# A change to a kernel

A Trainium2 kernel in Tile. Each change is traced through the code before it is run; then its result is given, and at the end why.

## The inputs

From the reference program:

~~~python
D_MODEL = 1024
BATCH = 1
SEQ = 512
DEPTH = 1
GLA_HEADS = 4
GLA_DK = D_MODEL // 8
GLA_DV = D_MODEL // 4
GLA_RANK = 16
GLA_TAU = 16.0
GLA_CHUNK = 64
SWA_HEADS = 16
SWA_KV_HEADS = 2
SWA_HEAD_DIM = 64
SWA_WINDOW = 128
ROPE_DIM = SWA_HEAD_DIM // 4
ROPE_THETA = 500000.0
D_FF = -((-8 * D_MODEL) // (3 * 256)) * 256
GLA_QK = GLA_HEADS * GLA_DK
GLA_V = GLA_HEADS * GLA_DV
SWA_Q = SWA_HEADS * SWA_HEAD_DIM
SWA_KV = SWA_KV_HEADS * SWA_HEAD_DIM
SPLIT_SIZES = (GLA_QK, GLA_QK, GLA_V, GLA_V, GLA_RANK, SWA_Q, SWA_KV, SWA_KV, D_MODEL, D_MODEL)
D_IN = sum(SPLIT_SIZES)
SPLIT_POINTS = tuple(int(s) for s in np.cumsum(SPLIT_SIZES)[:-1])
DEEPNORM_ALPHA = (2.0 * DEPTH) ** 0.25
DEEPNORM_BETA = (8.0 * DEPTH) ** -0.25
LN_EPS = 1e-5
RMS_EPS = 1e-6
kernel_name = 'hybrid_gla_swa_sink_gated_deepnorm'
_drawn_inputs = setup_inputs
def setup_inputs(seed: int = 0) -> dict:
    key = jax.random.key(seed)
    ks = jax.random.split(key, 18)
    f32 = jnp.float32
    L = DEPTH
    def nrm(k, shape, fan_in, scale=1.0):
        return jax.random.normal(k, shape, f32) * (scale * fan_in ** -0.5)
    def gain(k, shape):
        return 1.0 + 0.02 * jax.random.normal(k, shape, f32)
    def bias(k, shape, s=0.02):
        return s * jax.random.normal(k, shape, f32)
    x = jax.random.normal(ks[0], (BATCH, SEQ, D_MODEL), f32)
    offset = jax.random.randint(ks[1], (BATCH, 1), 0, 1024, dtype=jnp.int32)
    positions = offset + jnp.arange(SEQ, dtype=jnp.int32)[None, :]
    return {
        'x': x,
        'positions': positions,
        'w_in': nrm(ks[2], (L, D_MODEL, D_IN), D_MODEL),
        'w_decay_up': nrm(ks[3], (L, GLA_RANK, GLA_QK), GLA_RANK),
        'b_decay': bias(ks[4], (L, GLA_QK), 0.1),
        'gla_norm_g': gain(ks[5], (L, GLA_DV)),
        'w_branch_a': nrm(ks[6], (L, GLA_V, D_MODEL), GLA_V),
        'w_branch_b': nrm(ks[7], (L, SWA_Q, D_MODEL), SWA_Q),
        'sinks': 0.5 * jax.random.normal(ks[8], (L, SWA_HEADS), f32),
        'w_out': nrm(ks[9], (L, D_MODEL, D_MODEL), D_MODEL, DEEPNORM_BETA),
        'ln1_g': gain(ks[10], (L, D_MODEL)),
        'ln1_b': bias(ks[11], (L, D_MODEL)),
        'w_ffn_gate': nrm(ks[12], (L, D_MODEL, D_FF), D_MODEL),
        'w_ffn_up': nrm(ks[13], (L, D_MODEL, D_FF), D_MODEL),
        'w_ffn_down': nrm(ks[14], (L, D_FF, D_MODEL), D_FF, DEEPNORM_BETA),
        'ln2_g': gain(ks[15], (L, D_MODEL)),
        'ln2_b': bias(ks[16], (L, D_MODEL)),
    }
def setup_inputs(seed=0):
    import zlib
    import numpy as np
    out = dict(_drawn_inputs(seed))
    spreads = {}
    factors = {'w_decay_up': 3.239,
     'b_decay': 7.814,
     'gla_norm_g': 22.529,
     'sinks': 200.0,
     'ln1_g': 2.799,
     'ln1_b': 2.708,
     'ln2_g': 23.417,
     'ln2_b': 23.384,
     'w_branch_b': 3.981}
    for name, (base, spread) in spreads.items():
        noise = np.random.default_rng([zlib.crc32(name.encode()), seed]).standard_normal(out[name].shape)
        drawn = base * np.exp(spread * noise) if base else spread * noise
        out[name] = __import__('jax').numpy.asarray(drawn.astype(out[name].dtype))
    for name, factor in factors.items():
        out[name] = (out[name] * factor).astype(out[name].dtype)
    return out
~~~

## The kernel

This version passes the check below.

~~~python
import math
from contextlib import ExitStack, nullcontext
import concourse.bass as bass
import concourse.tile as tile
from concourse import mybir
from concourse.masks import make_identity
from concourse._compat import with_exitstack
F32 = mybir.dt.float32
F32R = mybir.dt.float32r
I32 = mybir.dt.int32
AF = mybir.ActivationFunctionType
ALU = mybir.AluOpType
AX = mybir.AxisListType
P = 128
T = 512
D = 1024
NK = D // P
NT = T // P
FF = 2816
NF = FF // P
RANK = 16
DK = 128
DV = 256
HD = 64
ALPHA = 2.0 ** 0.25
LN_EPS = 1e-5
RMS_EPS = 1e-6
TAU = 16.0
NEG = -3.0e38
C_QA, C_KA, C_VA, C_RA, C_DL = 0, 512, 1024, 2048, 3072
C_QB, C_KB, C_GA, C_GB = 3088, 4112, 4368, 5392
@with_exitstack
def tile_decoder_layer(
    ctx: ExitStack,
    tc: tile.TileContext,
    x: bass.AP,
    positions: bass.AP,
    w_in: bass.AP,
    w_decay_up: bass.AP,
    b_decay: bass.AP,
    gla_norm_g: bass.AP,
    w_branch_a: bass.AP,
    w_branch_b: bass.AP,
    sinks: bass.AP,
    w_out: bass.AP,
    ln1_g: bass.AP,
    ln1_b: bass.AP,
    w_ffn_gate: bass.AP,
    w_ffn_up: bass.AP,
    w_ffn_down: bass.AP,
    ln2_g: bass.AP,
    ln2_b: bass.AP,
    rope: bass.AP,
    out: bass.AP,
):
    nc = tc.nc
    PE, ACT, DVE, POOL = nc.tensor, nc.scalar, nc.vector, nc.gpsimd
    const = ctx.enter_context(tc.tile_pool(name="const", bufs=1))
    pool = ctx.enter_context(tc.tile_pool(name="pool", bufs=1))
    small = ctx.enter_context(tc.tile_pool(name="small", bufs=6))
    psum = ctx.enter_context(tc.tile_pool(name="psum", bufs=4, space=bass.MemoryType.PSUM))
    def big(name):
        return pool.tile([P, NK, T], F32R, tag="big", name=name, bufs=2)
    def hold(name, dt=F32):
        return pool.tile([P, 512], dt, tag="hold", name=name, bufs=44)
    def scratch(name, dt=F32):
        return pool.tile([P, 512], dt, tag="scratch", name=name, bufs=12)
    def stat(name, n):
        return small.tile([P, n], F32, tag=f"st{n}", name=name)
    def ps_mm(name):
        return psum.tile([P, 512], F32, tag="mm", name=name)
    def ps_at(name):
        return psum.tile([P, 512], F32, tag="at", name=name)
    xv, ov = x[0], out[0]
    wi = w_in[0]
    def cols(w, c0, n=256):
        v = w.rearrange("(k p) c -> p k c", p=P)
        return [v[:, k : k + 1024 // n, c0 : c0 + n] for k in range(0, NK, 1024 // n)]
    def rows(w, k0, nk, c0):
        v = w.rearrange("(k p) c -> p k c", p=P)
        return [v[:, k : k + 2, c0 : c0 + 512] for k in range(k0, k0 + nk, 2)]
    units = []
    index = {}
    def plan(key, srcs):
        index[key] = (len(units), len(srcs), srcs[0].shape[2])
        for s in srcs:
            units.append((key, s))
    plan("kv", cols(wi, C_KB))
    for j in range(2):
        plan(("qb", j), cols(wi, C_QB + 256 * j))
    plan(("va", 0), rows(wi, 0, NK, C_VA))
    for j in range(2, 4):
        plan(("qb", j), cols(wi, C_QB + 256 * j))
    plan(("va", 1), rows(wi, 0, NK, C_VA + 512))
    for j in range(2):
        plan(("ka", j), cols(wi, C_KA + 256 * j))
    for j in range(2):
        plan(("qa", j), cols(wi, C_QA + 256 * j))
    for j in range(4):
        plan(("r", j), cols(wi, C_RA + 256 * j))
    for j in range(4):
        plan(("gb", j), cols(wi, C_GB + 256 * j))
    for j in range(4):
        plan(("bb", j), cols(w_branch_b[0], 256 * j))
    for j in range(4):
        plan(("ga", j), cols(wi, C_GA + 256 * j))
    for j in range(4):
        plan(("ba", j), cols(w_branch_a[0], 256 * j))
    for j in range(2):
        plan(("wo", j), rows(w_out[0], 0, NK, 512 * j))
    for j in range(NF // 2):
        plan(("fg", j), cols(w_ffn_gate[0], 256 * j))
        plan(("fu", j), cols(w_ffn_up[0], 256 * j))
    for j in range(2):
        plan(("dn", j), rows(w_ffn_down[0], 0, NF, 512 * j))
    ahead = [3]
    NRAW = 3
    raws, ready = [], []
    def fetch_to(n):
        while len(raws) < min(n, len(units)):
            i = len(raws)
            src = units[i][1]
            raw = pool.tile([P, 1024], F32, tag="raw", name=f"raw{i}", bufs=NRAW)
            nc.sync.dma_start(raw.rearrange("p (a b) -> p a b", b=src.shape[2]), src)
            raws.append(raw)
    def prep_to(n):
        while len(ready) < min(n, len(units)):
            i = len(ready)
            fetch_to(i + 1)
            raw = raws[i]
            if units[i][0] == ("wo", 1):
                parts = [(hold(f"wh{i}_{n}", F32R), hold(f"wl{i}_{n}", F32R), raw[:, 512 * n : 512 * n + 512])
                         for n in range(2)]
            else:
                parts = [(pool.tile([P, 1024], F32R, tag="wh", name=f"wh{i}", bufs=5),
                          pool.tile([P, 1024], F32R, tag="wl", name=f"wl{i}", bufs=5), raw)]
            for wh, wl, src in parts:
                ACT.copy(wh, src)
                DVE.tensor_tensor(wl, src, wh.bitcast(F32), ALU.subtract)
            ready.append([p[0:2] for p in parts])
            fetch_to(i + NRAW)
    def weight(key, k, c0, n):
        first, cnt, width = index[key]
        per = 1024 // width
        i = first + k // per
        prep_to(i + 1 + ahead[0])
        c0 += (k % per) * width
        size = 1024 // len(ready[i])
        wh, wl = ready[i][c0 // size]
        return wh[:, c0 % size : c0 % size + n], wl[:, c0 % size : c0 % size + n]
    ident = const.tile([P, P], F32, tag="ident", name="ident")
    make_identity(nc, ident)
    wd = [hold(f"wd{i}", F32R) for i in range(2)]
    for i in range(2):
        POOL.memset(wd[i].bitcast(F32), 0.0)
    mask = const.tile([P, 2, P], F32, tag="mask", name="mask")
    POOL.memset(mask, 0.0)
    POOL.affine_select(out=mask[:, 0, :], in_=mask[:, 0, :], compare_op=ALU.is_gt, fill=NEG,
                       base=0, pattern=[[1, P]], channel_multiplier=-1)
    POOL.affine_select(out=mask[:, 1, :], in_=mask[:, 1, :], compare_op=ALU.is_ge, fill=NEG,
                       base=0, pattern=[[-1, P]], channel_multiplier=1)
    ones = hold("ones")
    POOL.memset(ones, 1.0)
    POOL.memset(ones.rearrange("p (c t) -> p c t", t=P)[:, :, 0:1], 0.0)
    eps = const.tile([P, 1], F32, tag="eps", name="eps")
    POOL.memset(eps, LN_EPS)
    bdec = const.tile([P, 4], F32, tag="bdec", name="bdec")
    gng = const.tile([P, 2], F32, tag="gng", name="gng")
    sink = const.tile([P, 16], F32, tag="sink", name="sink")
    ropec = const.tile([P, 2], F32, tag="ropec", name="ropec")
    xh, xl = big("xh"), big("xl")
    def split_evac(src, dh, dl):
        a = ACT.copy(dh, src)
        d = DVE.tensor_tensor(dl, src, dh.bitcast(F32), ALU.subtract)
        return a, d
    def transpose_in(src, t, dh, dl, tag):
        ts = slice(t * P, (t + 1) * P)
        for kg in range(2):
            pt = ps_at(f"pt_{tag}{t}_{kg}")
            for kk in range(4):
                PE.transpose(pt[:, kk * P : (kk + 1) * P], src[kg][:, kk * P : (kk + 1) * P], ident)
            ks_ = slice(4 * kg, 4 * kg + 4)
            done = split_evac(pt.rearrange("p (k t) -> p k t", t=P), dh[:, ks_, ts], dl[:, ks_, ts])
        return done
    def load_x(t):
        xr = [scratch(f"x{t}_{i}") for i in range(2)]
        for i in range(2):
            nc.sync.dma_start(xr[i], xv[t * P : (t + 1) * P, i * 512 : (i + 1) * 512])
        return xr
    def feat_tile(ps, key, m, dh, dl, n0=0, n1=T, low_last=False):
        steps = []
        for k in range(NK):
            h, l = weight(key, k, m * P, P)
            steps += [(0, k, h, dh), (0, k, h, dl), (1, k, l, dh)]
        if low_last:
            steps.sort(key=lambda s: s[0])
        for i, (_, k, w, d) in enumerate(steps):
            PE.matmul(ps[:, n0:n1], w, d[k][:, n0:n1] if isinstance(d, list) else d[:, k, n0:n1],
                      start=i == 0, stop=i == 3 * NK - 1)
    nc.scalar.preload_act_table(AF.Sin)
    xr = [load_x(0), load_x(1)]
    fetch_to(2)
    xr += [load_x(2), load_x(3)]
    wraw = scratch("wlow").rearrange("p (k c) -> p k c", k=16)
    nc.sync.dma_start(wraw[:, 0:NK, 0:16], wi[:, C_DL : C_DL + RANK].rearrange("(k p) c -> p k c", p=P))
    fetch_to(3)
    nc.sync.dma_start(ropec, rope)
    posi = scratch("posi", I32)
    nc.sync.dma_start(posi, positions.broadcast_to([P, T]))
    ur = scratch("upraw")
    for i in range(6):
        nc.gpsimd.dma_start(ur[16 * i : 16 * i + 16], w_decay_up[0])
    nc.gpsimd.dma_start(bdec, b_decay[0].rearrange("(h p) -> p h", p=P))
    nc.gpsimd.dma_start(sink, sinks.broadcast_to([P, 16]))
    nc.gpsimd.dma_start(gng, gla_norm_g[0].rearrange("(h p) -> p h", p=P))
    pk, pv, pd = ps_mm("pk"), ps_mm("pv"), ps_mm("pd")
    def low_rank_in(n0, n1):
        for k in range(NK):
            w = wd[k // 4][:, (k % 4) * P : (k % 4 + 1) * P]
            PE.matmul(pd[:, n0:n1], w, xh[:, k, n0:n1], start=k == 0, stop=False)
            PE.matmul(pd[:, n0:n1], w, xl[:, k, n0:n1], start=False, stop=k == NK - 1)
    ahead[0] = 0
    transpose_in(xr[0], 0, xh, xl, "x")
    transpose_in(xr[1], 1, xh, xl, "x")
    prep_to(2)
    feat_tile(pk, "kv", 0, xh, xl, 0, 256, low_last=True)
    feat_tile(pv, "kv", 1, xh, xl, 0, 256, low_last=True)
    for i in range(2):
        w = wd[i].rearrange("p (k c) -> p k c", k=4)
        wr = wraw[:, 4 * i : 4 * i + 4, 0:16]
        ACT.copy(w[:, :, 0:16], wr)
        DVE.tensor_tensor(w[:, :, 16:32], wr, w[:, :, 0:16].bitcast(F32), ALU.subtract)
    transpose_in(xr[2], 2, xh, xl, "x")
    act_last, dve_last = transpose_in(xr[3], 3, xh, xl, "x")
    low_rank_in(0, 256)
    feat_tile(pk, "kv", 0, xh, xl, 256, T)
    ahead[0] = 3
    with tc.issue_after(act_last.ins), tc.issue_after(dve_last.ins):
        prep_to(5)
    feat_tile(pv, "kv", 1, xh, xl, 256, T)
    low_rank_in(256, T)
    rcos, rsin = hold("rcos"), hold("rsin")
    ang, turns = scratch("ang"), scratch("turns")
    magic = 1.5 * 2.0 ** 23
    c1, c2 = 6.25, 0.03125
    c3 = math.floor((2 * math.pi - c1 - c2) * 2 ** 17) / 2 ** 17
    c4 = 2 * math.pi - c1 - c2 - c3
    PI = 3.1415925
    with tc.issue_after(dve_last.ins):
        DVE.tensor_copy(ang, posi)
        DVE.tensor_scalar(ang, ang, ropec[:, 0:1], None, ALU.mult)
        DVE.tensor_scalar(turns, ang, 1.0 / (2 * math.pi), magic, ALU.mult, ALU.add)
        DVE.tensor_scalar(turns, turns, -magic, None, ALU.add)
        for c in (c1, c2, c3, c4):
            DVE.scalar_tensor_tensor(ang, turns, -c, ang, ALU.mult, ALU.add)
        DVE.tensor_scalar(rsin, ang, PI, -PI, ALU.min, ALU.max)
        ACT.activation(rsin, rsin, AF.Sin)
        DVE.tensor_scalar(rsin, rsin, ropec[:, 1:2], None, ALU.mult)
        DVE.tensor_scalar(turns, ang, math.pi / 2, -2 * math.pi, ALU.is_gt, ALU.mult)
        DVE.scalar_tensor_tensor(rcos, ang, math.pi / 2, turns, ALU.add, ALU.add)
        DVE.tensor_scalar(rcos, rcos, PI, -PI, ALU.min, ALU.max)
        ACT.activation(rcos, rcos, AF.Sin)
    swap = [*range(8, 16), *range(0, 8), *range(16, 32)]
    def rotate(ps, name, scale):
        qs = scratch(f"{name}s")
        ACT.mul(qs, ps, scale)
        sh = scratch(f"{name}h")
        DVE.stream_shuffle(sh, qs, swap)
        POOL.tensor_tensor(qs, qs, rcos, ALU.mult)
        POOL.tensor_tensor(sh, sh, rsin, ALU.mult)
        DVE.tensor_tensor(qs, qs, sh, ALU.add)
        return qs
    LO, HI = slice(0, HD), slice(HD, P)
    kph = [hold(f"kph{i}", F32R) for i in range(2)]
    kpl = [hold(f"kpl{i}", F32R) for i in range(2)]
    vtok = hold("vtok")
    kr = rotate(pk, "kr", 1.0)
    for kv, own, oth in ((0, LO, HI), (1, HI, LO)):
        ACT.copy(kph[kv][own], kr[own])
        ACT.copy(kph[kv][oth], kr[own])
        DVE.tensor_tensor(kpl[kv][own], kr[own], kph[kv][own].bitcast(F32), ALU.subtract)
        DVE.tensor_tensor(kpl[kv][oth], kr[own], kph[kv][own].bitcast(F32), ALU.subtract)
    vf = scratch("vf")
    ACT.copy(vf, pv)
    def transpose_v():
        pvt = ps_at("pvt")
        for b in range(NT):
            PE.transpose(pvt[:, b * P : (b + 1) * P], vf[:, b * P : (b + 1) * P], ident)
        ACT.copy(vtok, pvt)
    qp = []
    def swa_query(j, m):
        pq = ps_mm(f"pq{j}_{m}")
        feat_tile(pq, ("qb", j), m, xh, xl)
        qr = rotate(pq, f"qr{j}_{m}", 0.125)
        for own, oth in ((LO, HI), (HI, LO)):
            t = hold(f"qp{len(qp)}", F32R)
            ACT.copy(t[own], qr[own])
            DVE.tensor_tensor(t[oth], qr[own], t[own].bitcast(F32), ALU.subtract)
            qp.append(t)
    obh, obl = [], []
    def swa_scores(g, b):
        kv = g // 2
        nb = 1 if b == 0 else 2
        nk = nb * P
        k0 = (b + 1 - nb) * P
        if b == 0:
            for a in range(2):
                obh.append(hold(f"obh{2 * g + a}", F32R))
                obl.append(hold(f"obl{2 * g + a}", F32R))
        mk = mask.rearrange("p a k -> p (a k)")[:, (2 - nb) * P :]
        hp = 4 // nb
        mx = stat(f"mx{g}_{b}", 4)
        sk = sink[:, 4 * g : 4 * g + 4]
        S = []
        for h0 in range(0, 4, hp):
            pt = ps_at(f"sc{g}_{b}_{h0}").rearrange("p (h k) -> p h k", h=hp)
            st = scratch(f"S{g}_{b}_{h0}").rearrange("p (h k) -> p h k", h=hp)
            for h in range(hp):
                q = qp[4 * g + h0 + h][:, b * P : (b + 1) * P]
                PE.matmul(pt[:, h, :], q, kph[kv][:, k0 : k0 + nk], start=True, stop=False)
                PE.matmul(pt[:, h, :], q, kpl[kv][:, k0 : k0 + nk], start=False, stop=True)
            for h in range(hp):
                S.append(st[:, h, :])
                DVE.tensor_tensor_reduce(st[:, h, :], pt[:, h, :], mk, 1.0, sk[:, h0 + h : h0 + h + 1],
                                         ALU.add, ALU.max, mx[:, h0 + h : h0 + h + 1])
        nm = stat(f"nm{g}_{b}", 4)
        DVE.tensor_scalar(nm, mx, -1.0, None, ALU.mult)
        es = stat(f"es{g}_{b}", 4)
        DVE.tensor_tensor(es, sk, mx, ALU.subtract)
        den = stat(f"den{g}_{b}", 4)
        for h in range(4):
            ACT.activation(S[h], S[h], AF.Exp, bias=nm[:, h : h + 1], accum_out=den[:, h : h + 1])
        ACT.activation(es, es, AF.Exp)
        DVE.tensor_tensor(den, den, es, ALU.add)
        DVE.reciprocal(den, den)
        for h in range(4):
            DVE.tensor_scalar(S[h], S[h], den[:, h : h + 1], None, ALU.mult)
        return S, nb
    def swa_values(g, b, S, nb):
        kv = g // 2
        PT = []
        for n in range(nb):
            pt = ps_at(f"pp{g}_{b}_{n}")
            for h in range(4):
                PE.transpose(pt[:, h * P : (h + 1) * P], S[h][:, n * P : (n + 1) * P], ident)
            d = scratch(f"PT{g}_{b}_{n}")
            if n == 0:
                ACT.copy(d, pt)
            else:
                DVE.tensor_copy(d, pt)
            PT.append(d.rearrange("p (h q) -> p h q", h=4))
        po = ps_at(f"po{g}_{b}").rearrange("p (a q) -> p a q", q=P)
        for n in range(nb):
            for par in range(2):
                blk = b + 1 - nb + n
                PE.matmul(po[par * HD : (par + 1) * HD, 0:2, :],
                          vtok[:, blk * P + kv * HD : blk * P + (kv + 1) * HD],
                          PT[n][:, par::2, :], start=n == 0, stop=n == nb - 1)
        bs = slice(b * P, (b + 1) * P)
        for a in range(2):
            split_evac(po[:, a, :], obh[2 * g + a][:, bs], obl[2 * g + a][:, bs])
    va = [[None] * 2 for c in range(NT)]
    def gla_values(j):
        for c in range(NT):
            va[c][j] = hold(f"va{c}_{j}")
        pa = [ps_mm(f"pva{j}_{c}") for c in range(NT)]
        for k in range(NK):
            h, l = weight(("va", j), k, 0, 512)
            for c in range(NT):
                cs = slice(c * P, (c + 1) * P)
                for i, (d, w) in enumerate(((xh, h), (xl, h), (xh, l))):
                    PE.matmul(pa[c], d[:, k, cs], w, start=k == 0 and i == 0, stop=k == NK - 1 and i == 2)
            if k == NK - 1:
                for c in range(NT):
                    ACT.copy(va[c][j], pa[c])
            if k % 2:
                yield
    def low_rank():
        ds_ = hold("dstack", F32R)
        ACT.copy(ds_[0:32], pd[0:32])
        ACT.copy(ds_[64:96], pd[0:32])
        DVE.tensor_tensor(ds_[32:64], pd[0:32], ds_[0:32].bitcast(F32), ALU.subtract)
        us = hold("upstack", F32R)
        ACT.copy(us[0:96], ur[0:96])
        DVE.tensor_tensor(us[64:96], ur[64:96], us[64:96].bitcast(F32), ALU.subtract)
        return ds_, us
    ks, qs, fdec, kt = [None] * 4, [None] * 4, [None] * 4, [None] * 4
    def decay(h, ds_, us):
        pz = ps_at(f"pz{h}")
        PE.matmul(pz, us[0:96, h * P : (h + 1) * P], ds_[0:96], start=True, stop=True)
        bd = bdec[:, h : h + 1]
        e, zm = scratch(f"e{h}"), scratch(f"zm{h}")
        ACT.activation(e, pz, AF.Abs, bias=bd)
        DVE.tensor_scalar(zm, pz, bd, 0.0, ALU.add, ALU.min)
        ACT.activation(e, e, AF.Exp, scale=-1.0)
        ACT.activation(e, e, AF.Ln, bias=1.0)
        POOL.tensor_tensor(zm, zm, e, ALU.subtract)
        DVE.tensor_tensor_scan(e, ones, zm, 0.0, ALU.mult, ALU.add)
        ev = e.rearrange("p (c t) -> p c t", t=P)
        mid, last = ev[:, :, 63:64], ev[:, :, 127:128]
        f = stat(f"f{h}", 4)
        DVE.tensor_tensor(f.unsqueeze(2), last, mid, ALU.subtract)
        DVE.tensor_tensor(f[:, 0:3].unsqueeze(2), f[:, 0:3].unsqueeze(2), mid[:, 1:4], ALU.add)
        fd = const.tile([P, 4], F32, tag=f"fd{h}", name=f"fd{h}")
        ACT.activation(fd, f, AF.Exp, scale=1.0 / TAU)
        fdec[h] = fd
        POOL.tensor_tensor(zm.rearrange("p (c t) -> p c t", t=P), ev, mid.broadcast_to([P, 4, P]), ALU.subtract)
        ks[h], qs[h] = hold(f"ks{h}"), hold(f"qs{h}")
        ACT.activation(ks[h], zm, AF.Exp, scale=-1.0 / TAU)
        ACT.activation(qs[h], zm, AF.Exp, scale=1.0 / TAU)
    def gla_key(h):
        ps = ps_mm(f"pka{h}")
        feat_tile(ps, ("ka", h // 2), h % 2, xh, xl)
        DVE.tensor_tensor(ks[h], ps, ks[h], ALU.mult)
    def gla_query(h):
        ps = ps_mm(f"pqa{h}")
        feat_tile(ps, ("qa", h // 2), h % 2, xh, xl)
        DVE.scalar_tensor_tensor(qs[h], ps, DK ** -0.5, qs[h], ALU.mult, ALU.mult)
    oah, oal = [None] * NK, [None] * NK
    rs = [None] * NK
    sc, orow = [None] * 4, [None] * 4
    ss = const.tile([P, 4, NT], F32, tag="ss", name="ss")
    def silu_r(i):
        ps = ps_mm(f"pr{i}")
        feat_tile(ps, ("r", i // 2), i % 2, xh, xl)
        rs[i] = hold(f"rs{i}")
        ACT.activation(rs[i], ps, AF.Sigmoid)
        DVE.tensor_tensor(rs[i], ps, rs[i], ALU.mult)
    def refine(y, v, w):
        DVE.reciprocal(y, y)
        if y.shape[1] == 1:
            DVE.tensor_scalar(w, v, y, y, ALU.mult, ALU.mult)
        else:
            DVE.tensor_tensor(w, y, y, ALU.mult)
            DVE.tensor_tensor(w, w, v, ALU.mult)
        DVE.tensor_scalar(w, w, -0.5, 1.5, ALU.mult, ALU.add)
        return DVE.tensor_tensor(y, y, w, ALU.mult)
    St = [[None] * NT for h in range(4)]
    vs = [None] * 4
    def pair(name, new=scratch):
        return new(f"{name}h", F32R), new(f"{name}l", F32R)
    def split(src, name):
        h, l = pair(name)
        split_evac(src, h, l)
        return h, l
    def product(out_, lhs, rhs, start, stop):
        for n, (i, j) in enumerate(((0, 0), (1, 0), (0, 1))):
            PE.matmul(out_, lhs[i], rhs[j], start=start and n == 0, stop=stop and n == 2)
    def part(hl, c, n):
        return [t[:, c * n : (c + 1) * n] for t in hl]
    def value(h, c):
        return part(vs[h][c // 2], c % 2, DV)
    def gla_pairs(h):
        pt = ps_at(f"gs{h}")
        for c in range(NT):
            cs = slice(c * P, (c + 1) * P)
            PE.matmul(pt[:, cs], ks[h][:, cs], qs[h][:, cs], start=True, stop=True)
        raw_ = hold(f"gsc{h}")
        ACT.copy(raw_, pt)
        rv = raw_.rearrange("p (c t) -> p c t", t=P)
        POOL.affine_select(out=rv, in_=rv, compare_op=ALU.is_ge, fill=0.0, base=0,
                           pattern=[[0, NT], [1, P]], channel_multiplier=-1)
        pk_ = ps_at(f"pkt{h}")
        for c in range(NT):
            PE.transpose(pk_[:, c * P : (c + 1) * P], ks[h][:, c * P : (c + 1) * P], ident)
        kt[h] = split(pk_, f"kt{h}")
        vs[h] = [pair(f"v{h}_{i}", hold) for i in range(2)]
        for c in range(NT):
            src = va[c][h // 2][:, (h % 2) * DV : (h % 2 + 1) * DV]
            vh, vl = value(h, c)
            ACT.copy(vh, src)
            POOL.tensor_tensor(vl, src, vh.bitcast(F32), ALU.subtract)
        qs[h] = split(qs[h], f"qs{h}")
        sc[h] = split(raw_, f"sc{h}")
    def gla_states(h):
        last = None
        pk_ = [ps_at(f"gk{h}_{i}") for i in range(2)]
        for c in range(NT - 1):
            p = pk_[c // 2][:, (c % 2) * DV : (c % 2 + 1) * DV]
            product(p, part(kt[h], c, P), value(h, c), True, True)
            S2 = pool.tile([P, DV], F32, tag="state", name=f"state{h}_{c}", bufs=2)
            f = fdec[h][:, c : c + 1]
            if c == 0:
                DVE.tensor_scalar(S2, p, f, None, ALU.mult)
            else:
                DVE.tensor_tensor(S2, p, last, ALU.add)
                DVE.tensor_scalar(S2, S2, f, None, ALU.mult)
            last = S2
            St[h][c + 1] = [pool.tile([P, DV], F32R, tag="state2", name=f"state{h}_{c}_{i}", bufs=6) for i in range(2)]
            split_evac(S2, *St[h][c + 1])
    def gla_rows(h):
        orow[h] = [hold(f"or{h}_{i}") for i in range(2)]
        for i in range(2):
            po = ps_at(f"go{h}_{i}")
            for cc in range(2):
                c = 2 * i + cc
                o = po[:, cc * DV : (cc + 1) * DV]
                product(o, part(sc[h], c, P), value(h, c), True, c == 0)
                if c:
                    product(o, part(qs[h], c, P), St[h][c], False, True)
            DVE.tensor_copy(orow[h][i], po)
            for cc in range(2):
                sq = pool.tile([P, DV], F32, tag="state", name=f"sq{h}_{i}_{cc}", bufs=2)
                ACT.activation(sq, orow[h][i][:, cc * DV : (cc + 1) * DV], AF.Square,
                               accum_out=ss[:, h, 2 * i + cc : 2 * i + cc + 1])
    def gla_norm():
        v = stat("vrms", 16)
        DVE.tensor_scalar(v, ss.rearrange("p h c -> p (h c)"), 1.0 / DV, RMS_EPS, ALU.mult, ALU.add)
        y, w = stat("yrms", 16), stat("wrms", 16)
        ACT.activation(y, v, AF.Sqrt)
        refine(y, v, w)
        return y
    def gla_out(h, y):
        for c in range(NT):
            oc = orow[h][c // 2][:, (c % 2) * DV : (c % 2 + 1) * DV]
            DVE.tensor_scalar(oc, oc, y[:, 4 * h + c : 4 * h + c + 1], None, ALU.mult)
        for d in range(2):
            i = 2 * h + d
            pt = ps_at(f"pot{h}_{d}")
            for c in range(NT):
                oc = orow[h][c // 2][:, (c % 2) * DV + d * P : (c % 2) * DV + (d + 1) * P]
                PE.transpose(pt[:, c * P : (c + 1) * P], oc, ident)
            DVE.scalar_tensor_tensor(rs[i], pt, gng[:, d : d + 1], rs[i], ALU.mult, ALU.mult)
            oah[i], oal[i] = hold(f"oah{i}", F32R), hold(f"oal{i}", F32R)
            ACT.copy(oah[i], rs[i])
            POOL.tensor_tensor(oal[i], rs[i], oah[i].bitcast(F32), ALU.subtract)
    gate = []
    def gate_b(i):
        ps = ps_mm(f"pgb{i}")
        feat_tile(ps, ("gb", i // 2), i % 2, xh, xl)
        t = hold(f"gb{i}")
        ACT.activation(t, ps, AF.Sigmoid)
        gate.append(t)
    LAG = 2
    todo = [(g, b) for g in range(4) for b in range(NT)]
    pend = []
    def swa_step():
        if todo:
            u = todo.pop(0)
            pend.append((*u, *swa_scores(*u)))
        if len(pend) > LAG or (pend and not todo):
            swa_values(*pend.pop(0))
    swa_query(0, 0)
    transpose_v()
    swa_query(0, 1)
    ds_, us = low_rank()
    tc.keep_in_program_order(nc.scalar.preload_act_table_set("natural_log_exp_and_others"))
    for m in range(2):
        swa_query(1, m)
        swa_step()
    for _ in gla_values(0):
        swa_step()
    for j in (2, 3):
        for m in range(2):
            swa_query(j, m)
            swa_step()
    for _ in gla_values(1):
        swa_step()
    decay(0, ds_, us)
    for h in range(4):
        gla_key(h)
        if h < 3:
            decay(h + 1, ds_, us)
        swa_step()
    fill = [lambda h=h: gla_query(h) for h in range(4)] + [lambda i=i: silu_r(i) for i in range(8)]
    while todo or pend:
        fill.pop(0)()
        swa_step()
    def pairs(h):
        while len(fill) > 11 - h:
            fill.pop(0)()
        gla_pairs(h)
    pairs(0)
    fill.pop(0)()
    gla_states(0)
    for h in range(4):
        if h < 3:
            pairs(h + 1)
        fill.pop(0)()
        gla_rows(h)
        if h < 3:
            fill.pop(0)()
            gla_states(h + 1)
    for step in fill:
        step()
    y = gla_norm()
    for i in range(8):
        gate_b(i)
        if i % 2:
            gla_out(i // 2, y)
    for j in range(4):
        for m in range(2):
            ps = ps_mm(f"pbb{j}_{m}")
            feat_tile(ps, ("bb", j), m, obh, obl)
            DVE.tensor_tensor(gate[2 * j + m], ps, gate[2 * j + m], ALU.mult)
    gate_a = []
    for j in range(4):
        for m in range(2):
            ps = ps_mm(f"pga{j}_{m}")
            feat_tile(ps, ("ga", j), m, xh, xl)
            t = hold(f"ga{j}_{m}")
            ACT.activation(t, ps, AF.Sigmoid)
            gate_a.append(t)
    mh, ml = [], []
    for j in range(4):
        for m in range(2):
            i = 2 * j + m
            ps = ps_mm(f"pba{j}_{m}")
            feat_tile(ps, ("ba", j), m, oah, oal)
            DVE.tensor_tensor(gate_a[i], ps, gate_a[i], ALU.mult)
            DVE.tensor_tensor(gate[i], gate[i], gate_a[i], ALU.add)
            th, tl = hold(f"mh{i}", F32R), hold(f"ml{i}", F32R)
            ACT.copy(th, gate[i])
            POOL.tensor_tensor(tl, gate[i], th.bitcast(F32), ALU.subtract)
            mh.append(th)
            ml.append(tl)
    def vec_bcast(v, name):
        ts = [hold(f"{name}{i}") for i in range(2)]
        for i in range(2):
            nc.gpsimd.dma_start(ts[i], v[:, i * 512 : (i + 1) * 512].broadcast_to([P, 512]))
        return ts
    res = [[hold(f"res{t}_{i}") for i in range(2)] for t in range(NT)]
    for t in range(NT):
        for i in range(2):
            nc.gpsimd.dma_start(res[t][i], xv[t * P : (t + 1) * P, i * 512 : (i + 1) * 512])
    g1, b1 = vec_bcast(ln1_g, "g1"), vec_bcast(ln1_b, "b1")
    def norm_part(ps, t, i, stats, slot, c0=0, c1=512):
        r = res[t][i][:, c0:c1]
        DVE.scalar_tensor_tensor(r, r, ALPHA, ps[:, c0:c1], ALU.mult, ALU.add)
        DVE.bn_stats(stats[:, slot, :], r)
    def norm_end(t, stats, g, b, name, aside=(0, 0), urgent=False):
        mv = stat(f"mv{name}{t}", 2)
        DVE.bn_aggr(mv, stats)
        y, v, w = stat(f"y{name}{t}", 1), stat(f"v{name}{t}", 1), stat(f"w{name}{t}", 1)
        ACT.activation(y, mv[:, 1:2], AF.Sqrt, bias=eps)
        DVE.tensor_scalar(v, mv[:, 1:2], LN_EPS, None, ALU.add)
        def centre(i):
            r = res[t][i]
            DVE.scalar_tensor_tensor(r, r, mv[:, 0:1], g[i], ALU.subtract, ALU.mult)
        centre(0)
        if not urgent:
            centre(1)
        scaled = refine(y, v, w)
        if urgent:
            centre(1)
        for i in range(2):
            c0 = aside[i]
            if c0 < 512:
                r = res[t][i][:, c0:]
                DVE.scalar_tensor_tensor(r, r, y, b[i][:, c0:], ALU.mult, ALU.add)
            if c0:
                r = res[t][i][:, :c0]
                ACT.mul(r, r, y)
                POOL.tensor_tensor(r, r, b[i][:, :c0], ALU.add)
        return scaled
    def new_stats(name):
        return [const.tile([P, 3, 6], F32, tag=f"bn{name}{t}", name=f"bn{name}{t}") for t in range(NT)]
    st1 = new_stats("a")
    pw = [ps_mm(f"pw{t}") for t in range(NT)]
    for k in range(NK):
        h, l = weight(("wo", 0), k, 0, 512)
        for t in range(NT):
            ts = slice(t * P, (t + 1) * P)
            for i, (d, w) in enumerate(((mh, h), (ml, h), (mh, l))):
                PE.matmul(pw[t], d[k][:, ts], w, start=k == 0 and i == 0, stop=k == NK - 1 and i == 2)
    for t in range(NT):
        norm_part(pw[t], t, 0, st1[t], 0)
    wo = [weight(("wo", 1), k, 0, 512) for k in range(NK)]
    h1h, h1l = big("h1h"), big("h1l")
    for t in range(NT):
        ps = ps_mm(f"pw1_{t}")
        ts = slice(t * P, (t + 1) * P)
        n = 0
        for k in range(NK):
            for d, w in ((mh, wo[k][0]), (ml, wo[k][0]), (mh, wo[k][1])):
                PE.matmul(ps, d[k][:, ts], w, start=n == 0, stop=n == 3 * NK - 1)
                n += 1
        norm_part(ps, t, 1, st1[t], 1)
        norm_end(t, st1[t][:, 0:2, :], g1, b1, "a")
        transpose_in(res[t], t, h1h, h1l, "h")
    ah, al = [], []
    def swiglu(f, pg, pu):
        sg = scratch(f"sg{f}")
        ACT.activation(sg, pg, AF.Sigmoid)
        DVE.tensor_tensor(sg, pg, sg, ALU.mult)
        DVE.tensor_tensor(sg, pu, sg, ALU.mult)
        new = hold if f < 18 else scratch
        th, tl = new(f"ah{f}", F32R), new(f"al{f}", F32R)
        ACT.copy(th, sg)
        POOL.tensor_tensor(tl, sg, th.bitcast(F32), ALU.subtract)
        ah.append(th)
        al.append(tl)
    first = [(m, key, ps_mm(f"p{key}{m}")) for key in ("fg", "fu") for m in range(2)]
    for n0, n1 in ((0, 256), (256, T)):
        for m, key, ps in first:
            feat_tile(ps, (key, 0), m, h1h, h1l, n0, n1)
    for m in range(2):
        swiglu(m, first[m][2], first[2 + m][2])
    for f in range(2, NF):
        pg, pu = ps_mm(f"pg{f}"), ps_mm(f"pu{f}")
        feat_tile(pg, ("fg", f // 2), f % 2, h1h, h1l)
        feat_tile(pu, ("fu", f // 2), f % 2, h1h, h1l)
        swiglu(f, pg, pu)
    g2, b2 = vec_bcast(ln2_g, "g2"), vec_bcast(ln2_b, "b2")
    st2 = new_stats("b")
    def down(k, t, ps, w, start, stop, c0=0, c1=512):
        ts = slice(t * P, (t + 1) * P)
        h, l = w
        for n, (d, w) in enumerate(((ah, h), (al, h), (ah, l))):
            PE.matmul(ps[:, c0:c1], d[k][:, ts], w[:, c0:c1], start=start and n == 0, stop=stop and n == 2)
    pw = [ps_mm(f"pdn0_{t}") for t in range(NT)]
    for k in range(NF):
        w = weight(("dn", 0), k, 0, 512)
        for t in range(NT):
            down(k, t, pw[t], w, k == 0, k == NF - 1)
    for t in range(NT):
        norm_part(pw[t], t, 0, st2[t], 0)
    spans = [[(0, 512)]] * (NT - 1) + [[(0, 256), (256, 512)]]
    pw = [[(ps_mm if len(c) == 1 else ps_at)(f"pdn1_{t}_{i}") for i in range(len(c))] for t, c in enumerate(spans)]
    split = NF - 8
    for k in range(split):
        w = weight(("dn", 1), k, 0, 512)
        for t in range(NT):
            for ps, span in zip(pw[t], spans[t]):
                down(k, t, ps, w, k == 0, False, *span)
    last = [weight(("dn", 1), k, 0, 512) for k in range(split, NF)]
    aside = [(0, 0), (0, 0), (512, 512), (256, 0)]
    scaled = None
    for t in range(NT):
        for n, (ps, span) in enumerate(zip(pw[t], spans[t])):
            for k in range(split, NF):
                down(k, t, ps, last[k - split], False, k == NF - 1, *span)
            with tc.issue_after(scaled.ins) if n else nullcontext():
                norm_part(ps, t, 1, st2[t], 1 + n, *span)
        scaled = norm_end(t, st2[t][:, 0 : 1 + len(spans[t]), :], g2, b2, "b", aside[t], t == NT - 1)
        nc.sync.dma_start(ov[t * P : (t + 1) * P, 0:512], res[t][0])
        nc.scalar.dma_start(ov[t * P : (t + 1) * P, 512:D], res[t][1])
_INS = ["x", "positions", "w_in", "w_decay_up", "b_decay", "gla_norm_g", "w_branch_a", "w_branch_b",
        "sinks", "w_out", "ln1_g", "ln1_b", "w_ffn_gate", "w_ffn_up", "w_ffn_down", "ln2_g", "ln2_b"]
def rope_constants():
    import numpy as np
    c = np.zeros((P, 2), np.float32)
    for p in range(P):
        d = p % HD
        if d < 16:
            c[p, 0] = np.float32(500000.0 ** (-(d % 8) / 8.0))
            c[p, 1] = -1.0 if d < 8 else 1.0
    return c
def kernel(**inputs):
    import numpy as np
    import concourse.bacc as bacc
    from concourse.bass_utils import run_bass_kernel_spmd
    nc = bacc.Bacc("TRN2", target_bir_lowering=False, num_devices=1)
    arrays, args = {}, []
    feed = [(n, np.ascontiguousarray(inputs[n])) for n in _INS] + [("rope", rope_constants())]
    for name, a in feed:
        arrays[f"in_{name}_dram"] = a
        args.append(nc.dram_tensor(f"in_{name}_dram", a.shape, mybir.dt.from_np(a.dtype), kind="ExternalInput").ap())
    args.append(nc.dram_tensor("out_0_dram", (1, T, D), F32, kind="ExternalOutput").ap())
    with tile.TileContext(nc, schedule_with_timeline_sim=True) as tc:
        tile_decoder_layer(tc, *args)
    r = run_bass_kernel_spmd(nc, [arrays], core_ids=[0])
    return r.results[0]["out_0_dram"]
~~~

## The check

Each version is built for the chip and then run in the instruction-level simulator with its race detector on. The run must end, and the outputs must be finite and agree with the reference within bounds. A version can fail by a data race, a semaphore race, a deadlock, NaN or inf, wrong values, a read of memory that it has not written, or a refusal by the build. The simulator fills memory that was never written with NaN and refuses most reads of bytes that still belong to an earlier tile. Tile gives a tile its slot at its first write; tiles of one tag take their slots in the order in which the code first writes them, while other ready work may be reordered; a deadlock over slots is found when the kernel is built.

## Change 1, to the kernel above

~~~diff
--- before.py
+++ after.py
@@ -62,7 +62,7 @@
     def big(name):
         return pool.tile([P, NK, T], F32R, tag="big", name=name, bufs=2)
     def hold(name, dt=F32):
-        return pool.tile([P, 512], dt, tag="hold", name=name, bufs=44)
+        return pool.tile([P, 512], dt, tag="hold", name=name, bufs=39)
     def scratch(name, dt=F32):
         return pool.tile([P, 512], dt, tag="scratch", name=name, bufs=12)
     def stat(name, n):
@@ -132,8 +132,8 @@
                 parts = [(hold(f"wh{i}_{n}", F32R), hold(f"wl{i}_{n}", F32R), raw[:, 512 * n : 512 * n + 512])
                          for n in range(2)]
             else:
-                parts = [(pool.tile([P, 1024], F32R, tag="wh", name=f"wh{i}", bufs=5),
-                          pool.tile([P, 1024], F32R, tag="wl", name=f"wl{i}", bufs=5), raw)]
+                parts = [(pool.tile([P, 1024], F32R, tag="wh", name=f"wh{i}", bufs=4),
+                          pool.tile([P, 1024], F32R, tag="wl", name=f"wl{i}", bufs=4), raw)]
             for wh, wl, src in parts:
                 ACT.copy(wh, src)
                 DVE.tensor_tensor(wl, src, wh.bitcast(F32), ALU.subtract)
@@ -423,7 +423,7 @@
     def silu_r(i):
         ps = ps_mm(f"pr{i}")
         feat_tile(ps, ("r", i // 2), i % 2, xh, xl)
-        rs[i] = hold(f"rs{i}")
+        rs[i] = pool.tile([P, 512], F32, tag="rs", name=f"rs{i}", bufs=8)
         ACT.activation(rs[i], ps, AF.Sigmoid)
         DVE.tensor_tensor(rs[i], ps, rs[i], ALU.mult)
     def refine(y, v, w):
@@ -501,8 +501,9 @@
             DVE.tensor_copy(orow[h][i], po)
             for cc in range(2):
                 sq = pool.tile([P, DV], F32, tag="state", name=f"sq{h}_{i}_{cc}", bufs=2)
-                ACT.activation(sq, orow[h][i][:, cc * DV : (cc + 1) * DV], AF.Square,
-                               accum_out=ss[:, h, 2 * i + cc : 2 * i + cc + 1])
+                o = orow[h][i][:, cc * DV : (cc + 1) * DV]
+                DVE.tensor_tensor_reduce(sq, o, o, 1.0, 0.0, ALU.mult, ALU.add,
+                                         ss[:, h, 2 * i + cc : 2 * i + cc + 1])
     def gla_norm():
         v = stat("vrms", 16)
         DVE.tensor_scalar(v, ss.rearrange("p h c -> p (h c)"), 1.0 / DV, RMS_EPS, ALU.mult, ALU.add)
~~~

### Trace

**Step 1. The diff, hunk by hunk.**
- Tag "hold" goes from `bufs=44` to `bufs=39`. Each slot is 512 × 4 = 2048 bytes per partition.
- Tags "wh" and "wl" go from `bufs=5` to `bufs=4` each, at 4096 bytes per slot.
- `rs[i]` leaves "hold" for a new tag "rs", `bufs=8`, 2048 bytes each, 8 tiles in all.
- The sum of squares in `gla_rows` moves from `ACT.activation(... AF.Square, accum_out=...)` to `DVE.tensor_tensor_reduce`. It uses `sq` (tag "state"), `orow` and `ss`.

**Step 2. Space.** "hold" loses 5 × 2048 = 10240 bytes, "wh" and "wl" lose 8192, and "rs" adds 16384. The net change is -2048 bytes, so SBUF shrinks against a version that builds.

**Step 3. The DVE reduce.** Output `sq` is [P, 256] F32, and both inputs are the same [P, 256] slice `o` in SBUF, starting at partition 0. With both inputs in one quadrant, the hang that the Trainium skill describes for VectorE inputs starting in different quadrants does not apply. The arguments (scale 1.0, scalar 0.0, mult, add, accumulator) have the positions of the call in `swa_scores`, so `ss` receives sum(o*o). The writes cover columns 2i+cc = 0..3 for each h, all 16 before `gla_norm` reads them. `orow[h][i]` is written just before by `DVE.tensor_copy`; Tile tracks that RAW on the tile. Values match the old form.

**Step 4. Tag "rs".** `silu_r` runs for i = 0..7, which fills 8 slots, so no tile waits. `gla_out` updates `rs[i]` in place after `silu_r(i)`, since all remaining `fill` steps run before `gla_norm()`. This closes cleanly.

**Step 5. "wh"/"wl" with 4 slots.** `weight` prepares up to i+1+3 units, which is the current one plus three: four units. In `feat_tile` with 256-wide columns a tile spans two units. Reads of unit i come before reads of i+1 in code order, and unit i+4 waits only for readers of unit i. The `last` list near the end holds k = 14..21 of `("dn", 1)`: units for k pairs, four units, exactly 4 slots. Nothing is planned after `("dn", 1)`, so no fifth slot is asked for. In the opening of the FFN, `first` reads `("fg",0)` and `("fu",0)`, 2 + 2 = 4 units, twice (columns 0:256, then 256:512). The first pass prepares beyond them, and the extra units wait for slots until the second pass has read unit 0. That second pass needs only the four already held, so it can go on.

**Step 6. "hold" during attention and GLA.** Can 39 slots carry it? At `decay(2)` the live tiles are `ones`, `kph[1]`, `kpl[1]`, `vtok` (4), `ds_`, `us` (2), qp12..15 (4), obh/obl (16), va (8), and ks/qs of heads 0 and 1 (4): 38. `ks2` takes the 39th and `qs2` would be the 40th. The following `swa_scores(3, 3)` needs no hold, and its matmuls are the last readers of qp12..15, `kph[1]` and `kpl[1]`. They are ready work and may go first, so six slots come free. A stall, not a cycle.

**Step 7. "hold" in the gates.** After `gla_rows(3)` the live tiles are ob 16 and orow 8. Each head then adds 2 gb and 4 oah/oal and releases 2 orow. After four heads the count is 16 + 8 + 16 = 40, so `oal7` finds no slot. The `pbb` matmuls read obh/obl, write "mm" banks and update `gate` in place; none needs `oal7` or a new hold. Once they finish, 16 slots are free. Again a stall that ends.

**Step 8. "hold" at `("wo", 1)`.** mh/ml 16, res 8, g1/b1 4, and the four units of `("wo", 1)` at 4 holds each give 16: 44, the old constant. With 39, 11 of those 16 fit: k = 0..4 whole and wh of k = 5. Tile `mh[0]` is released after the matmul of `pw1_3` at k = 0. All four `pw1_t` can own an "mm" bank after `norm_part` frees `pw[t]`, so k = 0..4 can run for every t ahead of the blocked k = 5. That needs reordering but is not a closed cycle by the printed lines.

**Step 9. "hold" in the FFN.** `new = hold if f < 18 else scratch` is unchanged. It asks for 18 × 2 = 36 holds. The 8 `res` tiles are still live: after norm 1 they are the residual that `norm_part(pw[t], t, 0, st2[t], 0)` and the later `norm_part(ps, t, 1, ...)` read and update. So 44 slots are asked for at once, and 39 exist.
- f = 0: 8 + 2 = 10 live, once g1, b1, mh/ml and wo are gone.
- f = 7: 8 + 16 = 24.
- f = 14: 8 + 30 = 38.
- f = 15: `ah15` takes slot 39, and `al15` has none.

**Step 10. Can reordering free a slot here?** `res` is released only after the final norm and the output DMAs. `ah[0]` and `al[0]` are read by `down` in both the dn0 and the dn1 loops, so their release needs the dn1 matmuls at k = 0. Those write `pdn1_t_i`, three of which (t = 0..2) use tag "mm". That tag has 4 banks, first written in code order: `pdn0_0..3` come before `pdn1_0_0` and take all four. `pdn0_t` is released after `norm_part(pw[t], t, 0, ...)`, which needs the chain through k = 21. At k = 15 that chain reads `al[15]`. The chain closes: `al15` waits for a hold, the hold waits for the dn1 reads of `ah[0]`, those wait for an "mm" bank, the bank waits for dn0 to finish, and dn0 waits for `al15`.

Could the scratch tiles of f = 18..21 help? They do not supply `al15`, nor `ah16`..`al17`, which also need holds. No other hold tile is live that could be released: 8 `res` and 31 ah/al make 39.

**Step 11. Weighing.** The stalls of steps 6 to 8 can be resolved by ready work. The one in steps 9 and 10 depends only on counts and first-write order, so it holds on every schedule. The move of `rs` removed 8 tiles from "hold", but those tiles are dead by the FFN, where the demand of 44 is untouched. The space sum, the new reduce and the new tag show no fault. The forecast is a slot deadlock, expected to be found when the kernel is built.

Verdict before the run: it deadlocks (chance of passing: 3 in 100).

### Result

The version deadlocked.

~~~text
DeadlockException: Deadlock detected!
Tile al15_5737 (needed by I-5739, InstTensorTensor from kernel.py::691) is waiting for a slot of tag 'hold' of pool 'pool' (bufs=39); all of that tag's slots are held by ah0_4748, ah10_5398, ah11_5456, ah12_5538, ah13_5596, ah14_5678, ah15_5736, ah1_4756, ah2_4838, ah3_4896, ah4_4978, ah5_5036, ah6_5118, ah7_5176, ah8_5258, ah9_5316, al0_4749, al10_5399, al11_5457, al12_5539, al13_5597, al14_5679, al1_4757, al2_4839, al3_4897, al4_4979, al5_5037, al6_5119, al7_5177, al8_5259, al9_5317, res0_0_4098, res0_1_4099, res1_0_4100, res1_1_4101, res2_0_4102, res2_1_4103, res3_0_4104, res3_1_4105.
Tile wh129_6416 (needed by I-6418, InstTensorCopy from kernel.py::138) is waiting for a slot of tag 'wh' of pool 'pool' (bufs=4); all of that tag's slots are held by wh125_6296, wh126_6326, wh127_6356, wh128_6386.
Tile raw132_6450 (needed by I-6451, InstDMACopy from kernel.py::124) is waiting for a slot of tag 'raw' of pool 'pool' (bufs=3); all of that tag's slots are held by raw129_6360, raw130_6390, raw131_6420.
If the tiles on a line above must be live at the same time, raise bufs= for their tag or give some of them another tag.
  line 761, in kernel: with tile.TileContext(nc, schedule_with_timeline_sim=True) as tc:
~~~

## Trying a fix

Steps 9 and 10 found it: the message's `al15` waits on tag "hold" (`bufs=39`), filled by 8 `res` and 31 `ah`/`al` tiles. Five further slots are needed. The eight equal "rs" slots, idle after `gla_out`, can supply them without raising a count.

~~~diff
--- before.py
+++ after.py
@@ -686,5 +686,7 @@
         DVE.tensor_tensor(sg, pg, sg, ALU.mult)
         DVE.tensor_tensor(sg, pu, sg, ALU.mult)
-        new = hold if f < 18 else scratch
+        def late(name, dt=F32):
+            return pool.tile([P, 512], dt, tag="rs", name=name, bufs=8)
+        new = hold if f < 14 else late if f < 18 else scratch
         th, tl = new(f"ah{f}", F32R), new(f"al{f}", F32R)
         ACT.copy(th, sg)
~~~

Tiles 14 to 17 of `ah` and `al` take exactly the eight "rs" slots, so "hold" needs 28 + 8 = 36 of 39. Then `g2` and `b2` ask for four: three fit, and the last waits for `ah0` or another tile after dn1's reads, which need neither vector. Space is unchanged. The build had scheduled past the earlier tight points, though changed timing or a value fault hidden by the deadlock remains possible. Chance of passing: 91 in 100.

The patched version passed the check.

The run confirms that the build no longer stops and that the values agree; the patched version was not run on a chip. The patch cures the fault by supplying eight slots where five were missing. Every line of the change stays. It leaves no spare slot: "rs" is full in the FFN, and the second tile of `b2` waits for dn1 reads. In the kernel before the change, the 44 slots were full there and all four tiles of `g2` and `b2` had to wait. Tiles 0 to 3 of `ah` and `al` could have moved instead; no run tested that.

## Why change 1 failed

The deciding rule comes from the stated check: a tile gets its slot at its first write, and here it keeps it until its last reader, so tiles live at once need a slot each. Before the change, `bufs=44` equalled the FFN's demand. Moving `rs` out of "hold" did not lower that demand, because those tiles are dead by then.

On a chip. The build stops while the instructions are being ordered, so no program exists and nothing reaches a chip.

The trace in hindsight. Steps 9 and 10 decided it. The message adds a second link, wh129, which the trace did not list: the first dn1 weight waits for a "wh" slot, and those are held by the last four dn0 units, of which wh125 carries k = 14 and 15. Step 5 is too general in "Reads of unit i come before reads of i+1 in code order". `feat_tile(..., low_last=True)` sorts the low products last, so unit 0 of "kv" is read after unit 1, and the later "kv" calls read it again. With every 256-wide key, the call for m = 1 reads the key's first unit again after the call for m = 0 has read its second. It is harmless: the unit four places on waits for those later reads, and they need only the key's own units, which already hold slots. The sentence "unit i+4 waits only for readers of unit i" also fails at `("wo", 1)`: its units 70 to 73 take "hold" slots, so unit 74 waits for the "wh" and "wl" slots of unit 66. That wait ends when the `("wo", 0)` matmuls have read unit 66. The message shows that slot ordering got as far as the FFN, so the stalls of steps 6 to 8 did not stop the build first. The patched version keeps the 39 "hold" slots and the 4 "wh" and "wl" slots and passes, so those stalls end there too.

To carry over. When a change lowers `bufs` of a shared tag and moves some tiles out of it, count the tag's live tiles in every phase, not only where the moved tiles were live. Where the count exceeds the slots, follow the releases of the tiles that hold them: it is a deadlock if every one of them waits on the tile that lacks a slot, and only a stall if one can come without it.
